# A change to a kernel

A Trainium2 kernel in raw Bass. Each change is traced through the code before it is run; then its result is given, and at the end why.

## The inputs

From the reference program:

~~~python
D_MODEL = 1024
BATCH = 1
SEQ = 1024
DEPTH = 2
DEC_BATCH = 8
DEC_SEQ = 4
PAST_LEN = 256
PAGE_SIZE = 128
N_META = 16
N_A_LAYERS = DEPTH // 2
N_B_LAYERS = DEPTH - N_A_LAYERS
CONV_WIDTH = 3
N_HEADS = 16
HEAD_DIM = D_MODEL // N_HEADS
ATTN_DIM = N_HEADS * HEAD_DIM
D_FF = 4 * D_MODEL
Q_BLOCK = 128
RMS_EPS = 1e-6
FORGET_BIAS = 3.0
NEG_INF = -1e30
kernel_name = "yoco_shortconv_fox_decoder_step"
_drawn_inputs = setup_inputs
def setup_inputs(seed: int = 0) -> dict:
    key = jax.random.key(seed)
    ks = jax.random.split(key, 26)
    f32 = jnp.float32
    n_pages = PAST_LEN // PAGE_SIZE
    n_used = DEC_BATCH * n_pages
    n_pool = (5 * n_used + 3) // 4
    def nrm(k, shape, scale):
        return scale * jax.random.normal(k, shape, f32)
    return {
        "x_prompt": nrm(ks[0], (BATCH, SEQ, D_MODEL), 1.0),
        "x_sample": nrm(ks[1], (DEC_BATCH, DEC_SEQ, D_MODEL), 1.0),
        "cache_k": nrm(ks[2], (n_pool, PAGE_SIZE, N_HEADS, HEAD_DIM), 1.0),
        "cache_v": nrm(ks[3], (n_pool, PAGE_SIZE, N_HEADS, HEAD_DIM), 1.0),
        "cache_logf": jax.nn.log_sigmoid(FORGET_BIAS + nrm(ks[4], (n_pool, PAGE_SIZE, N_HEADS), 1.0)),
        "state_conv": nrm(ks[5], (N_A_LAYERS, DEC_BATCH, CONV_WIDTH - 1, D_MODEL), 1.0),
        "page_table": jax.random.permutation(ks[6], n_pool)[:n_used].reshape(DEC_BATCH, n_pages).astype(jnp.int32),
        "meta_tokens": nrm(ks[7], (N_META, D_MODEL), 1.0),
        "norm_mix": 1.0 + nrm(ks[8], (DEPTH, D_MODEL), 0.02),
        "norm_mlp": 1.0 + nrm(ks[9], (DEPTH, D_MODEL), 0.02),
        "conv_w_in": nrm(ks[10], (N_A_LAYERS, D_MODEL, 3 * D_MODEL), D_MODEL ** -0.5),
        "conv_w": nrm(ks[11], (N_A_LAYERS, CONV_WIDTH, D_MODEL), CONV_WIDTH ** -0.5),
        "conv_w_out": nrm(ks[12], (N_A_LAYERS, D_MODEL, D_MODEL), D_MODEL ** -0.5),
        "norm_kv": 1.0 + nrm(ks[13], (D_MODEL,), 0.02),
        "w_kv": nrm(ks[14], (D_MODEL, 2 * ATTN_DIM), D_MODEL ** -0.5),
        "k_norm": 1.0 + nrm(ks[15], (HEAD_DIM,), 0.02),
        "w_f": nrm(ks[16], (D_MODEL, N_HEADS), 0.5 * D_MODEL ** -0.5),
        "b_f": FORGET_BIAS + nrm(ks[17], (N_HEADS,), 0.1),
        "w_q": nrm(ks[18], (N_B_LAYERS, D_MODEL, ATTN_DIM), D_MODEL ** -0.5),
        "q_norm": 1.0 + nrm(ks[19], (N_B_LAYERS, HEAD_DIM), 0.02),
        "w_o": nrm(ks[20], (N_B_LAYERS, ATTN_DIM, D_MODEL), ATTN_DIM ** -0.5),
        "mlp_w1": nrm(ks[21], (DEPTH, D_MODEL, D_FF), D_MODEL ** -0.5),
        "mlp_w2": nrm(ks[22], (DEPTH, D_FF, D_MODEL), D_FF ** -0.5),
    }
def setup_inputs(seed=0):
    import zlib
    import numpy as np
    out = dict(_drawn_inputs(seed))
    spreads = {}
    factors = {'norm_mlp': 2.736, 'norm_kv': 2.733, 'k_norm': 8.193, 'q_norm': 8.0, 'cache_logf': 16.632}
    for name, (base, spread) in spreads.items():
        noise = np.random.default_rng([zlib.crc32(name.encode()), seed]).standard_normal(out[name].shape)
        drawn = base * np.exp(spread * noise) if base else spread * noise
        out[name] = __import__('jax').numpy.asarray(drawn.astype(out[name].dtype))
    for name, factor in factors.items():
        out[name] = (out[name] * factor).astype(out[name].dtype)
    return out
~~~

## The kernel

This version passes the check below. Parts that the changes do not touch are left out, as marked.

~~~python
from contextlib import ExitStack
import numpy as np
import concourse.bass as bass
from concourse import mybir
F32 = mybir.dt.float32
F32R = mybir.dt.float32r
I32 = mybir.dt.int32
ALU = mybir.AluOpType
ACT = mybir.ActivationFunctionType
P = 128
D = 1024
KC = D // P
# ... lines 13 to 15 left out
DB, DQ = 8, 4
NS = DB * DQ
TOK = NPR + NS
# ... lines 19 to 21 left out
NH, HD = 16, 64
PAST, PAGE = 256, 128
NPAGE = PAST // PAGE
# ... lines 25 to 115 left out
HEADS = NH
# ... lines 117 to 155 left out
KEYS = PAST + NS
D_TURN, D_ROWS, D_OUT = 4, 5, 6
SLOT = 7
TURN_AT = [{0: 0, 2: 1, 4: 2, 5: 3}] + [{0: 0, 2: 1, 4: 2}] * (DB - 1)
def trunk(nc, a, out):
    ctx = ExitStack()
    with ctx:
# ... lines 163 to 170 left out
        ACC, _ = place("acc", [P, KC, T])
        hid0 = at[0]
        HH, hid1 = place("hid_hi", [P, KC, T], F32R)
        HL, _ = place("hid_lo", [P, KC, T], F32R)
# ... lines 175 to 181 left out
        KSS, o = place("k_sample_t", [P, KC, NS], offset=o)
# ... lines 183 to 188 left out
        assert staged <= o - 4 * KC * NS
        QS, _ = place("q_all", [P, KC, T], offset=hid1)
        IN, _ = place("tokens_in", [P, NT, D], offset=hid0)
# ... lines 192 to 194 left out
        WL, _ = place("w_lo", [P, 2, KC, P], F32R)
        IDR, _ = place("ident", [P, P], F32R)
# ... lines 197 to 199 left out
        MASK, _ = place("mask", [P, P], F32R, offset=ones0)
# ... lines 201 to 205 left out
        LF, _ = place("gate_logits", [NH, T])
        CST, cst1 = place("conv_states", [P, KC, DB * (CW - 1)], offset=lf0)
        UL, _ = place("conv_last", [P, KC, (DB + 1) * (CW - 1)], offset=cst1)
        VIN, _ = place("vectors_in", [N_VEC, P], offset=lf0 + 1088)
        att0 = at[0]
        XH, _ = place("x_hi", [P, KC, T], F32R)
        XL, _ = place("x_lo", [P, KC, T], F32R)
        R, _ = place("rms_inv", [P, T])
# ... lines 214 to 222 left out
        TRI, _ = place("token_rms_inv", [P, NT], offset=o)
        ot0 = at[0]
        OT, _ = place("out_tiles", [P, NT, P])
# ... lines 226 to 232 left out
        STI, _ = place("states_in", [DB * (CW - 1), D], offset=kw0)
        CO, _ = place("conv_out", [(DB + 1) * (CW - 1), D], offset=kw0)
        YO, _ = place("y_out", [P, NT, D], offset=att0)
        WFR, o = place("wf_raw", [P, KC, NH], offset=kwe)
        WFX, o = place("wf_hi_lo", [P, KC, 3 * NH], F32R, offset=o)
        BF, _ = place("b_f", [NH, 1], offset=att1)
        PTAB, o = place("page_ids", [1, DB * NPAGE], I32, offset=att1 + 32)
# ... lines 240 to 293 left out
        LFX, _ = place("gate_logits_lo", [NH, T], offset=hid1 + slot * 2)
        LT, _ = place("logf_tiles", [P, NT, NH], offset=hid1 + slot * 5)
        MASKF, _ = place("mask_f32", [P, P], offset=hid1 + slot * 5 + 1024)
# ... lines 297 to 311 left out
            def put(name, shape, dt=F32):
                t, where[0] = place(name, shape, dt, offset=where[0])
                assert where[0] <= att1, (name, where[0] - att1)
                return t
            return put, where
        put, prompt_end = areas(att0)
        VH = put("v_hi", [P, 2, NT, P], F32R)
        VL = put("v_lo", [P, 2, NT, P], F32R)
        PF = put("probs_f32", [P, 2, 768])
        PBH = put("probs_hi", [P, HI_RING, 768], F32R)
        PBL = put("probs_lo", [P, HI_RING, 768], F32R)
        PF8 = put("tail_f32", [P, 2, TAIL])
        P8H = put("tail_hi", [P, 2, TAIL], F32R)
        P8L = put("tail_lo", [P, 2, TAIL], F32R)
        INV = put("inv_sums", [P, NPR])
        OS = put("o_and_sums", [P, 2, NPR])
        SM = put("sums_spread", [65, 2, 16])
        SI = put("inv_spread", [65, 2, 16])
        late = prompt_end[0]
        VRAW = put("v_raw", [P, NT, P])
        for tiles, name in ((QA, "q_hi_ext2"), (CK, "k_hi_ext2")):
            tiles.append(put(name, [P, NPR], F32R))
        HQ = NH * DQ
        QBW = (2 * HQ + 2 * DQ) * KC + HQ + 2 * DQ
        put, decode_end = areas(att0)
        VPG = put("v_page", [P, NPAGE, D])
        KTH = put("k_t_hi", [P, KC, KEYS], F32R)
        KTL = put("k_t_lo", [P, KC, KEYS], F32R)
        VPH = put("v_page_hi", [P, NPAGE, D], F32R)
        VD = put("v_new_hi_hi_lo", [3 * NS, D], F32R)
        VN, _ = place("v_new", [3 * NS, D], offset=decode_end[0])
        VPL = put("v_page_lo", [P, NPAGE, D], F32R)
# ... lines 344 to 350 stand in the diff
        CSF = put("past_sums", [NH, DB * KEYS])
        CSH = put("sums_hi", [NH, KEYS], F32R)
        CSL = put("sums_lo", [NH, KEYS], F32R)
# ... lines 354 to 360 stand in the diff
        M4 = put("mask_new", [HQ, DQ])
        MB = put("mask_by_seq", [HQ, DB, NS])
        MBC = put("mask_row", [HQ, KEYS])
        DST = put("d_stats", [HQ, 3, 2])
        MW, _ = place("mask_wide", [HQ, NH, DQ], offset=heads0 + 128)
        put, early = areas(att1 - 4 * (2 * NPAGE * D + DB * NPAGE * NH))
        assert early[0] >= max(late_end[0], prompt_end[0]), (early[0], late_end[0], prompt_end[0])
        KPG = put("k_page", [P, 2, NPAGE, D])
        LPG = put("logf_page", [P, DB * NPAGE, NH])
        CS = CSF[:, :].rearrange("h (b k) -> h b k", b=DB)
        UP = T2[:, 0:CW - 1 + NPR]
        US = T2[:, CW - 1 + NPR:CW - 1 + NPR + DB * (DQ + CW - 1)].rearrange("p (b t) -> p b t", b=DB)
        PS = ctx.enter_context(nc.psum_tensor("ps", [P, 8, 512], F32))
        def banks(x):
            return x.rearrange("p (g w) -> p g w", g=G)
        def sem(name):
            return ctx.enter_context(nc.semaphore(name))
        in_loaded = [sem(f"in_loaded{t}") for t in range(NT)]
        vec_loaded, gate_w_loaded, dx_done = sem("vec_loaded"), sem("gate_w_loaded"), sem("dx_done")
        w_loaded = [sem("w_loaded0"), sem("w_loaded1")]
        w_hi, w_lo = sem("w_hi"), sem("w_lo")
        unit_done, unit_read = sem("unit_done"), sem("unit_read")
        aux_done, aux_read = sem("aux_done"), sem("aux_read")
        const_ready, zero_ready, heads_zero = sem("const_ready"), sem("zero_ready"), sem("heads_zero")
        x_free = sem("x_free")
        x_hi, x_lo, x_sq, x_ssq = sem("x_hi"), sem("x_lo"), sem("x_sq"), sem("x_ssq")
# ... lines 387 to 400 left out
        conv_stored = sem("conv_stored")
        st_hi, st_lo, ks_kept = sem("st_hi"), sem("st_lo"), sem("ks_kept")
        st_kept = [sem("st_kept0"), sem("st_kept1")]
        z_sq, z_hi, z_lo, z_inv, z_fin = sem("z_sq"), sem("z_hi"), sem("z_lo"), sem("z_inv"), sem("z_fin")
        kv_stored = sem("kv_stored")
        gate_hi, gate_lo = sem("gate_hi"), sem("gate_lo")
        bf_loaded, gate_step, gate_act = sem("bf_loaded"), sem("gate_step"), sem("gate_act")
        logf_stored, c_stored = sem("logf_stored"), sem("c_stored")
        lt_kept = sem("lt_kept")
        p_const, p_round, ext_ready, p_wide = sem("p_const"), sem("p_round"), sem("ext_ready"), sem("p_wide")
        h_loaded = [sem(f"h_loaded{i}") for i in range(SETS)]
        x_loaded, sm_loaded, inv_stored, inv_loaded = (
            [sem(f"{x}{i}") for i in range(2)]
            for x in ("x_loaded", "sm_loaded", "inv_stored", "inv_loaded"))
        v_loaded, v_hi, v_lo = sem("v_loaded"), sem("v_hi"), sem("v_lo")
        mx_done, red_done, nm_ready, nm_kept = sem("mx_done"), sem("red_done"), sem("nm_ready"), sem("nm_kept")
        st_done, e_done, h_done, l_done = sem("st_done"), sem("e_done"), sem("h_done"), sem("l_done")
        pv_done, acc_free = sem("pv_done"), sem("acc_free")
        m_init, v_zero, vo_ones, inv_done, o_fin = sem("m_init"), sem("v_zero"), sem("vo_ones"), sem("inv_done"), sem("o_fin")
        ids_loaded, lp_loaded, vn_loaded = sem("ids_loaded"), sem("lp_loaded"), sem("vn_loaded")
        dk_loaded, dv_loaded = [sem(f"dk_loaded{i}") for i in range(2)], sem("dv_loaded")
        d_const, d_mask, d_sums, ex_ready = sem("d_const"), sem("d_mask"), sem("d_sums"), sem("ex_ready")
        kn_hi, kn_lo, vn_hi, vn_lo = sem("kn_hi"), sem("kn_lo"), sem("vn_hi"), sem("vn_lo")
        past_done, past_kept, mb_ready = sem("past_done"), sem("past_kept"), sem("mb_ready")
        dt_done, dt_hi, dt_used = sem("dt_done"), sem("dt_hi"), sem("dt_used")
        qc_hi, qc_lo, dv_hi, dv_lo = sem("qc_hi"), sem("qc_lo"), sem("dv_hi"), sem("dv_lo")
# ... lines 427 to 432 stand in the diff
            if not isinstance(value, (int, np.integer)) or value > 0:
                eng.wait_ge(s, value)
        wait_value = {}
        def ge_apart(eng, s, value):
            if not isinstance(value, (int, np.integer)):
                if eng not in wait_value:
                    wait_value[eng] = eng.alloc_register("wait_value")
                eng.reg_add(wait_value[eng], value, 0)
                eng.wait_ge(const_ready, 1)
                eng.wait_ge(s, wait_value[eng])
            else:
                ge(eng, s, value)
        def sides(t):
            return 128 * t, min(128, TOK - 128 * t)
        pe, act, dve, pool, sp = nc.tensor, nc.scalar, nc.vector, nc.gpsimd, nc.sync
        def ax_in(t, c):
            return AX_IN + 2 * t + c + (2 if t >= VEC_AT else 0)
        def bank_in(n):
            return 4 + n % 4
        def load_unit(w, row0, col0, c, i=0, stride=2):
            u = c + stride * i
            ge_apart(sp, w_lo, u - 1)
            src = w.rearrange("(k p) n -> p k n", p=P)[:, row0:row0 + KC, bass.ds(col0, P)] \
                if isinstance(row0, int) else \
                w.rearrange("(k p) n -> p k n", p=P)[:, bass.ds(row0, KC), bass.ds(col0, P)]
            sp.dma_start(RAW[:, c % 2], src).then_inc(w_loaded[c % 2], 16)
# ... lines 459 to 465 left out
        def cut_unit(c, i=0, stride=2):
# ... lines 467 to 470 left out
            dve.tensor_tensor(WL[:, s], RAW[:, s], WH[:, s].bitcast(F32), ALU.subtract).then_inc(w_lo, 1)
# ... lines 472 to 493 left out
        def residual_lo(split, m):
            dve.wait_ge(x_hi, 8 * SPLIT_AT[split] + m + 1)
            dve.scalar_tensor_tensor(XL[:, m], ACC[:, m], vecs[:, bass.ds(SPLITS[split] + m, 1)],
                                     XH[:, m].bitcast(F32), ALU.mult, ALU.subtract).then_inc(x_lo, 1)
# ... lines 498 to 500 left out
        def rms_split_lo(s):
            dve.wait_ge(ssq_hi, s)
            dve.tensor_tensor(T2R[:, :], T2[:, 0:T], T1R[:, :].bitcast(F32), ALU.subtract).then_inc(ssq_lo, 1)
        def column_sums(first, weights, wait, hi=None, groups=range(G)):
# ... lines 505 to 602 left out
        def a_cut(B, n):
# ... lines 604 to 606 left out
            dve.tensor_tensor(flat(SL[n]), flat(W_SRC[n]), flat(SH[n]).bitcast(F32), ALU.subtract).then_inc(a_lo, 1)
        def a_sums(B, x):
            a11, a12, a21, a22 = (flat(RAWA[q]) for q in ("a11", "a12", "a21", "a22"))
            if x == 1:
                dve.wait_ge(a_loaded[1], 32 * B + 32)
                dve.tensor_tensor(flat(S1F), a21, a22, ALU.add).then_inc(a_sum, 1)
            elif x == 2:
                dve.wait_ge(a_loaded[0], 32 * B + 32)
                dve.wait_ge(a_sum, 4 * B + 1)
                dve.tensor_tensor(a21, a21, a11, ALU.subtract).then_inc(a_sum, 1)
            elif x == 3:
                dve.wait_ge(a_sum, 4 * B + 2)
                dve.tensor_tensor(flat(S2F), a21, a22, ALU.add).then_inc(a_sum, 1)
            else:
                dve.wait_ge(a_sum, 4 * B + 3)
                dve.tensor_tensor(flat(S4F), a12, flat(S2F), ALU.subtract).then_inc(a_sum, 1)
# ... lines 623 to 714 left out
        def op_lo(n, pieces, raw):
            dve.tensor_tensor(h_flat(pieces[1], n), h_flat(raw, n), h_flat(pieces[0], n).bitcast(F32), ALU.subtract)               .then_inc(second_lo, 1)
# ... lines 717 to 734 left out
        def hidden_sum(l, g, x):
# ... lines 736 to 753 left out
            dve.tensor_tensor(t[to], t[p], t[q], ALU.subtract).then_inc(h_sum, 1)
        def weight_sum(l, g, x):
# ... lines 756 to 758 left out
            if x == 1:
                dve.wait_ge(w_in["C"], weights_in(l, g, "C"))
                dve.wait_ge(w_in["D"], weights_in(l, g, "D"))
                to, p, q, op = "E", "C", "D", ALU.add
            elif x == 2:
                dve.wait_ge(w_in["A"], weights_in(l, g, "A"))
                to, p, q, op = "C", "C", "A", ALU.subtract
            elif x == 3:
                if g:
                    dve.wait_ge(down_done, steps_done(l, STEPS * (g - 1) + 4))
                to, p, q, op = "F", "C", "D", ALU.add
            else:
# ... lines 771 to 773 left out
                to, p, q, op = "G", "B", "F", ALU.subtract
            dve.tensor_tensor(t[to], t[p], t[q], op).then_inc(w_sum, 1)
        def second_add(l, i):
# ... lines 777 to 786 left out
            for to in targets:
                mm = dve.tensor_tensor(two(to), pair(PAIRS2[l][i]), two(to), ALU.add)
# ... lines 789 to 794 left out
        def add_u(l, m0, h):
            dve.wait_ge(down_read, second_at(l, NP2 - 5, 3))
            to = ACC[:, m0:m0 + KC // 2, HALF * h:HALF * h + HALF]
            dve.tensor_tensor(to, to, U[:, :, :], ALU.add).then_inc(w_sum, 1)
        def plain_add(l, m):
# ... lines 800 to 802 left out
            dve.tensor_tensor(x, PS[:, b:b + 4, 0:QW], x, ALU.add).then_inc(down_read, 2)
        def x_first(k):
            dve.tensor_tensor(XOF[1][:, k], half(ACC[:, k], 1), half(ACC[:, k], 0), ALU.subtract).then_inc(w_sum, 1)
# ... lines 806 to 819 left out
        def u_sum(B, x):
# ... lines 821 to 839 left out
            dve.tensor_tensor(two(to), pair(p), two(other), ALU.add).then_inc(m_read, 1)
# ... lines 841 to 887 left out
        def reduce_max(h, u):
# ... lines 889 to 899 left out
            else:
                i, a, b = x
                to = NMX[:, i - 1, 1 + a // 512:2 + a // 512]
                if b == max_rows(i)[0] + P:
# ... lines 904 to 906 left out
                    dve.tensor_tensor_reduce(out=MASKED_ROW[n][:, 0:b - a], in0=PS[:, bank, 0:b - a],
                                             in1=WIDE_MASK[n][:, 512 - (b - a):512], scale=1.0, scalar=-3e38,
                                             op0=ALU.add, op1=ALU.max, accum_out=to).then_inc(red_done, 1)
# ... lines 910 to 926 left out
        def logits(t):
            h, g = divmod(t, NG)
            if h == HEADS:
# ... lines 930 to 970 left out
        def probs_lo(t):
# ... lines 972 to 976 left out
            dve.tensor_tensor(PBL[:, t % HI_RING, 0:nb * w], PF[:, t % 2, 0:nb * w],
                              PBH[:, t % HI_RING, 0:nb * w].bitcast(F32), ALU.subtract).then_inc(l_done, 1)
            if g == NG - 1:
                dve.tensor_tensor(P8L[0:TAIL, h % 2], PF8[0:TAIL, h % 2], P8H[0:TAIL, h % 2].bitcast(F32),
                                  ALU.subtract).then_inc(l_done, 1)
# ... lines 982 to 989 left out
        def values_lo(h):
# ... lines 991 to 993 left out
            dve.tensor_tensor(VL[:, hh, :, own], v_raw(m)[:, :, own], VH[:, hh, :, own].bitcast(F32), ALU.subtract)\
# ... lines 995 to 1055 left out
        def q_blocks(low, hh):
            w, first = 2 * HQ + 2 * DQ, HQ * low + DQ * hh
# ... lines 1058 to 1065 left out
        def d_keys_lo(b, x):
            dve.wait_ge(dt_hi, 4 * b + x + 1)
            dve.tensor_tensor(KTL[d_part(x)], ps_turned(), KTH[d_part(x)].bitcast(F32), ALU.subtract).then_inc(dt_used, 1)
# ... lines 1069 to 1074 left out
        def d_queries_lo(b):
            dve.wait_ge(qc_hi, 3 * (b + 1))
            for hh in range(2):
                dve.tensor_tensor(q_blocks(1, hh), d_queries(b, hh), q_blocks(0, hh).bitcast(F32), ALU.subtract)\
                   .then_inc(qc_lo, 1)
            dve.scalar_tensor_tensor(CSL[:, :], CS[:, b], -1.0 / SCALE, CSH[:, :].bitcast(F32),
                                     ALU.mult, ALU.subtract).then_inc(qc_lo, 1)
        def d_logits(b):
# ... lines 1083 to 1088 left out
            out = PS[0:HQ, D_ROWS, 0:KEYS]
            pairs = PS[0:2 * HQ, D_ROWS, 0:KEYS]
            for m in range(KC):
                both = QB2[:, 2 * HQ * m:2 * HQ * m + 2 * HQ]
                if m < KC - 1:
                    pe.matmul(pairs, both, KTH[:, m], start=(m == 0), stop=False)
                pe.matmul(out, both[:, 0:HQ], KTL[:, m], start=False, stop=False)
            pe.matmul(out, EX[:, :], CSH[:, :], start=False, stop=False)
            pe.matmul(out, EX[:, :], CSL[:, :], start=False, stop=False)
            pe.matmul(pairs, both, KTH[:, KC - 1], start=False, stop=True).then_inc(ds_done, 1)
        def d_cross(b):
            act.wait_ge(ds_done, b + 1)
            ge(act, ds_used, b)
            act.activation(SX[:, :], PS[HQ:2 * HQ, D_ROWS, 0:KEYS], ACT.Copy).then_inc(dx_done, 1)
        def d_max(b):
# ... lines 1104 to 1108 left out
            dve.tensor_tensor(MBX[:, :], MBC[:, :], SX[:, :], ALU.add).then_inc(dx_done, 1)
            dve.wait_ge(dx_done, 2 * b + 2)
            dve.tensor_tensor_reduce(out=SD[:, 0:KEYS], in0=PS[0:HQ, D_ROWS, 0:KEYS], in1=MBX[:, :], scale=-SCALE,
                                     scalar=3e38, op0=ALU.add, op1=ALU.min, accum_out=DST[:, 0, c:c + 1])\
               .then_inc(ds_used, 1)
        def d_exp(b):
            c = b % 2
            act.wait_ge(ds_used, b + 1)
            act.activation(SD[:, 0:KEYS], SD[:, 0:KEYS], ACT.Exp, scale=-1.0, bias=DST[:, 0, c:c + 1],
                           accum_out=DST[:, 1, c:c + 1]).then_inc(de_done, 1)
        def d_norm(b):
            c = b % 2
            dve.wait_ge(de_done, b + 1)
            dve.reciprocal(DST[:, 2, c:c + 1], DST[:, 1, c:c + 1]).then_inc(dn_done, 1)
            dve.wait_ge(dn_done, 4 * b + 1)
            dve.tensor_scalar(SD[:, KEYS:KEYS + NS], SD[:, PAST:KEYS], DST[:, 2, c:c + 1], None, ALU.mult).then_inc(dn_done, 1)
            dve.tensor_scalar(SD[:, KEYS + NS:KEYS + 2 * NS], SD[:, PAST:KEYS], DST[:, 2, c:c + 1], None, ALU.mult)\
               .then_inc(dn_done, 1)
            dve.wait_ge(dn_done, 4 * b + 3)
            dve.tensor_scalar(SD[:, 0:KEYS], SD[:, 0:KEYS], DST[:, 2, c:c + 1], None, ALU.mult).then_inc(dn_done, 1)
        def ps_probs():
            return PS[:, D_ROWS, KEYS:KEYS + (NPAGE + 1) * HQ]
        def d_turn_probs(b):
            ge(pe, dp_used, 2 * b)
            pe.wait_ge(dn_done, 4 * b + 4)
            for g in range(NPAGE + 1):
                keys = min(P, KEYS + 2 * NS - P * g)
                mm = pe.transpose(PS[0:keys, D_ROWS, KEYS + HQ * g:KEYS + HQ * g + HQ], SD[:, P * g:P * g + keys],
                                  ident[0:HQ, 0:HQ])
            mm.then_inc(dp_done, 1)
# ... lines 1139 to 1151 stand in the diff
            ge(act, dw_done, 2 * b)
            act.activation(VPH[:, :, :], VPG[:, :, :], ACT.Copy).then_inc(dv_hi, 1)
        def d_values_lo(b, g=None):
            dve.wait_ge(dv_hi, b + 1)
            dve.wait_ge(vn_lo, 1)
            pages = slice(0, NPAGE) if g is None else slice(g, g + 1)
            dve.tensor_tensor(VPL[:, pages, :], VPG[:, pages, :], VPH[:, pages, :].bitcast(F32), ALU.subtract)\
               .then_inc(dv_lo, NPAGE if g is None else 1)
        def d_weigh(b, h):
            if h == 0:
                if b == 0:
                    pe.wait_ge(acc_free, 3 * HEADS)
                    pe.wait_ge(vn_lo, 1)
                pe.wait_ge(dv_lo, NPAGE * (b + 1))
# ... lines 1166 to 1181 stand in the diff
            ge(pe, do_used, 4 * b)
            for m in range(KC):
                mm = pe.transpose(PS[:, D_TURN, HQ * m:HQ * m + HQ], OD[:, P * m:P * m + P], ident[0:HQ, 0:HQ])
            mm.then_inc(do_done, 1)
        def d_output(b):
            act.wait_ge(do_done, b + 1)
            w = HQ + 2 * DQ
            for hh in range(2):
                for m0, m1 in ((0, KC - 1), (KC - 1, KC)):
                    half = slice(HD * hh, HD * hh + HD)
                    src = PS[half, D_TURN, w * m0 + DQ * hh:w * (m1 - 1) + DQ * hh + DQ] if m1 - m0 == 1 else \
                        PS[half, D_TURN, DQ * hh:DQ * hh + w * (KC - 1)].rearrange("p (m x) -> p m x", x=w)[:, :, 0:DQ]
                    to = QS[half, m0, NPR + DQ * b:NPR + DQ * b + DQ] if m1 - m0 == 1 else \
                        QS[half, m0:m1, NPR + DQ * b:NPR + DQ * b + DQ]
                    act.activation(to, src, ACT.Copy).then_inc(do_used, 1)
        def o_split_hi(m):
            act.wait_ge(st_done, NG * HEADS)
            act.wait_ge(o_fin, 2 * m + 2)
            act.activation(HH[:, m, 0:2 * GW], QS[:, m, 0:2 * GW], ACT.Copy).then_inc(o_hi, 1)
        def o_split_lo(m):
            dve.wait_ge(o_hi, m + 1)
            dve.tensor_tensor(HL[:, m, 0:2 * GW], QS[:, m, 0:2 * GW], HH[:, m, 0:2 * GW].bitcast(F32), ALU.subtract)\
               .then_inc(o_lo, 1)
        def o_rest_hi(m):
            act.wait_ge(o_fin, HEADS)
            act.activation(HH[:, m, 2 * GW:NPR], QS[:, m, 2 * GW:NPR], ACT.Copy).then_inc(rest_hi, 1)
        def o_rest_lo(m):
            dve.wait_ge(rest_hi, m + 1)
            dve.tensor_tensor(HL[:, m, 2 * GW:NPR], QS[:, m, 2 * GW:NPR], HH[:, m, 2 * GW:NPR].bitcast(F32),
                              ALU.subtract).then_inc(rest_lo, 1)
# ... lines 1212 to 1218 left out
        def attention_loaders(stage_out):
# ... lines 1220 to 1246 left out
            def load_inverse(h):
                m, hh = head(h)
                own, _ = halves(hh)
                sp.wait_ge(inv_done, h + 1)
                sp.dma_start(inv_rows[h].rearrange("(p x) -> p x", x=16), SI[:, hh]).then_inc(inv_stored[hh], 16)
                sp.wait_ge(inv_stored[hh], 16 * (m + 1))
                ge(sp, o_fin, h - 1)
                sp.dma_start(INV[own, :], inv_rows[h:h + 1].to_broadcast([HD, NPR])).then_inc(inv_loaded[hh], 16)
# ... lines 1255 to 1271 left out
            def load_pages(cache, to, index, done, pages=range(NPAGE)):
# ... lines 1273 to 1277 left out
            def load_k(b, pages=range(NPAGE)):
                ge(sp, dt_done, 4 * (b - 1))
                load_pages(a["cache_k"], KPG[:, b % 2], NPAGE * b, dk_loaded[b % 2], pages)
            def load_v_pages(b):
                ge(sp, dv_lo, NPAGE * b)
                load_pages(a["cache_v"], VPG, NPAGE * b, dv_loaded)
# ... lines 1284 to 1287 left out
            def load_o(n):
                load_unit(a["w_o"][0], 0, P * (n % KC), U_O + n)
            def prompt_loads():
                for h in range(HEADS):
                    if h:
                        if h + 1 < HEADS:
                            load_cross(h + 1)
                        if h + 2 < HEADS:
                            load_head(h + 2)
                        spread_sums(h - 1)
                        load_inverse(h - 1)
                    if h % 2 == 0 and h + 2 < HEADS:
                        load_v(h // 2 + 1)
                    if h == 3:
                        stage_out(2 * KC - 2)
                    if h == 6:
                        stage_out(2 * KC - 1)
                    if h == 7:
                        sp.wait_ge(st_kept[0], 32 * KC)
                        sp.wait_ge(st_kept[1], 32 * KC)
                    if 7 <= h < 7 + DB * NPAGE // 2:
                        load_logf(2 * h - 14)
                        load_logf(2 * h - 13)
                    if 8 <= h < 8 + 2 * NPAGE:
                        load_k((h - 8) // NPAGE, [(h - 8) % NPAGE])
                spread_sums(HEADS - 1)
                sp.wait_ge(pv_done, NG * HEADS)
# ... lines 1315 to 1322 stand in the diff
                    if n + 1 < DB:
                        load_k(n + 1)
                    load_v_pages(n)
                    load_o(n + 3)
            return load_head, load_cross, attention_loads
        def extend(n):
            pool.memset(CK[n][EXT].bitcast(F32), 0.0).then_inc(ext_ready, 1)
            pool.wait_ge(ext_ready, 4 * n + 1)
            pool.memset(QA[n][EXT].bitcast(F32), 0.0).then_inc(ext_ready, 1)
            pool.wait_ge(ext_ready, 4 * n + 2)
            pool.memset(CK[n][HD:HD + 1].bitcast(F32), 1.0).then_inc(ext_ready, 1)
            pool.wait_ge(ext_ready, 4 * n + 3)
            pool.memset(QA[n][HD:HD + 3].bitcast(F32), 1.0).then_inc(ext_ready, 1)
            pool.wait_ge(ext_ready, 4 * n + 4)
        def wide_mask(n):
            pool.memset(WIDE_MASK[n][:, :], 0.0).then_inc(p_const, 1)
            pool.wait_ge(p_const, 3 + n)
            pool.affine_select(out=WIDE_MASK[n][:, :], in_=WIDE_MASK[n][:, :], compare_op=ALU.is_ge, fill=MASKED,
                               base=512 - P, pattern=[[-1, 512]], channel_multiplier=1).then_inc(p_wide, 1)
        def attention_pool():
            pool.wait_ge(unit_done, U_K)
            pool.wait_ge(x_ssq, 16)
            extend(0)
            pool.memset(MASKF[:, :], 0.0).then_inc(p_const, 1)
            pool.wait_ge(p_const, 1)
            pool.affine_select(out=MASKF[:, :], in_=MASKF[:, :], compare_op=ALU.is_ge, fill=MASKED, base=0,
                               pattern=[[-1, P]], channel_multiplier=1).then_inc(p_const, 1)
# ... lines 1350 to 1365 left out
            pool.wait_ge(v_lo, HEADS)
            pool.wait_ge(st_done, NG * (HEADS - 1))
# ... lines 1368 to 1371 left out
            pool.affine_select(out=EXF[:, :], in_=EXF[:, :], compare_op=ALU.is_ge, fill=0.0, base=0,
                               pattern=[[1, HQ]], channel_multiplier=-DQ).then_inc(d_const, 1)
# ... lines 1374 to 1376 left out
            pool.affine_select(out=EXF[:, :], in_=EXF[:, :], compare_op=ALU.is_ge, fill=0.0, base=DQ - 1,
                               pattern=[[-1, HQ]], channel_multiplier=DQ).then_inc(d_const, 1)
# ... lines 1379 to 1384 left out
        def attention_scalar(square, root, inverse, stage_hi):
# ... lines 1386 to 1390 left out
            for t in range(2, NG * HEADS):
# ... lines 1392 to 1396 left out
                if 0 <= h < HEADS - 1 and g in SHIFT_AT:
                    keep_shift(h + 1, SHIFT_AT[g])
                if 0 < h < HEADS - 1 and g == 0:
                    keep_shift(h, "C")
                elif h == HEADS - 2 and g == NG - 1:
# ... lines 1402 to 1411 left out
                    square(U_Q, KC - 1, 1)
                if t == 2 * NG + 3:
                    act.wait_ge(red_done, N_RED)
                    stage_hi(2 * KC - 2, QS[:, KC - 2, 0:NPR])
                if t == 3 * NG + 3:
                    round_unit(U_O + 1)
                if t == NG * (NORM_HEAD + G) + 3:
                    inverse(AX_Q + 3 * KC)
                if t == NG * (NORM_HEAD + G + 1) + 3:
                    stage_hi(2 * KC - 1, QS[:, KC - 1, 0:NPR])
                h, g = divmod(t, NG)
                if g == 2 and h < HEADS - 1:
                    values_hi(h + 1)
                if h == HEADS - 1 and g in (2, 4):
                    past_copy(g - 2)
                    past_copy(g - 1)
            for m in range(3):
                o_split_hi(m)
            keep_chunk(HEADS - 1, len(CHUNKS) - 1)
            act.wait_ge(pv_done, NG * HEADS)
            d_keys_hi(0, 0)
            o_split_hi(3)
            act.activation(KTH[:, :, PAST:KEYS], KSS[:, :, :], ACT.Copy).then_inc(kn_hi, 1)
            d_queries_hi(0)
            for x in range(1, 4):
                d_keys_hi(0, x)
# ... lines 1438 to 1449 stand in the diff
                    d_keys_hi(n, 1)
                d_probs_hi(n - 1)
                d_keys_hi(n, 2)
                d_keys_hi(n, 3)
                d_queries_hi(n)
                if n <= 4:
                    round_unit(U_O + n + 1)
                d_keep(n - 1)
                d_values_hi(n)
                d_output(n - 1)
                if 4 < n < DB - 1:
                    round_unit(U_O + n + 1)
                d_cross(n)
                if n < DB - 1:
                    d_keys_hi(n + 1, 0)
                d_exp(n)
                for m in range(2 * n - 2, min(2 * n, KC)):
                    o_rest_hi(m)
            d_probs_hi(DB - 1)
            round_unit(U_O + DB)
            d_keep(DB - 1)
            d_output(DB - 1)
            act.wait_ge(do_used, 4 * DB)
            act.activation(HH[:, :, NPR:T], QS[:, :, NPR:T], ACT.Copy).then_inc(rest_hi, 1)
            round_unit(U_O + DB + 1)
        def past_copy(g):
# ... lines 1476 to 1490 left out
        def attention_vector(head_lo, head_fin, stage_lo):
# ... lines 1492 to 1494 left out
            for t in range(NG * HEADS):
                h, g = divmod(t, NG)
                if t + 1 < NG * HEADS:
                    probs_lo(t + 1)
                if h + 1 < HEADS:
# ... lines 1500 to 1515 left out
                if t == NG * (NORM_HEAD + G) + 5:
                    dve.wait_ge(st_kept[0], 32 * KC)
                    head_fin(2 * KC - 1, 1, G_QN, QS[:, KC - 1])
                if t == NG * (NORM_HEAD + G + 1) + 5:
                    stage_lo(2 * KC - 1, QS[:, KC - 1, 0:NPR])
                if h and g == 4:
                    invert_sums(h - 1)
                if h and g == 7 and h < HEADS - 1:
                    divide(h - 1)
                if h == HEADS - 1:
                    if g == 1:
                        mask_rows()
                    if g == 4:
                        past_scan(0)
            for m in range(3):
                o_split_lo(m)
            dve.wait_ge(st_done, NG * HEADS)
            dve.memset(ones[:, :].bitcast(F32), 1.0).then_inc(const_ready, 1)
            d_keys_lo(0, 0)
            o_split_lo(3)
            dve.wait_ge(kn_hi, 1)
            dve.tensor_tensor(KTL[:, :, PAST:KEYS], KSS[:, :, :], KTH[:, :, PAST:KEYS].bitcast(F32),
                              ALU.subtract).then_inc(kn_lo, 1)
            d_queries_lo(0)
            invert_sums(HEADS - 1)
            for x in range(1, 4):
                d_keys_lo(0, x)
# ... lines 1543 to 1555 stand in the diff
            for n in range(1, DB):
                if n > 1:
                    d_keys_lo(n, 1)
                d_probs_lo(n - 1)
                if n == 1:
                    past_scan(1)
                d_keys_lo(n, 2)
                d_keys_lo(n, 3)
                d_queries_lo(n)
# ... lines 1565 to 1570 stand in the diff
                    cut_unit(U_O + n + 1)
                d_max(n)
                if n < DB - 1:
                    d_keys_lo(n + 1, 0)
                d_norm(n)
                for m in range(2 * n - 2, min(2 * n, KC)):
                    o_rest_lo(m)
                if n < DB - 1:
                    past_scan(n + 1)
# ... lines 1580 to 1585 stand in the diff
            add_prompt(DB - 1)
            cut_unit(U_O + DB + 1)
        def tail_ones():
            for hh in range(2):
                _, other = halves(hh)
                dve.memset(VH[:, hh, NT - 1, other].bitcast(F32), 0.0).then_inc(v_zero, 1)
            dve.memset(P8H[:, :, :].bitcast(F32), 0.0).then_inc(v_zero, 1)
            dve.memset(P8L[:, :, :].bitcast(F32), 0.0).then_inc(v_zero, 1)
            dve.wait_ge(v_zero, 6)
            for hh in range(2):
                _, other = halves(hh)
                dve.memset(VH[0:LASTP, hh, NT - 1, other].bitcast(F32), 1.0).then_inc(v_zero, 1)
        def mask_rows():
            dve.wait_ge(d_const, 11)
            dve.tensor_reduce(M4[:, :], MW[:, :, :].rearrange("r h j -> r j h"), mybir.AxisListType.X, ALU.add)\
               .then_inc(d_mask, 1)
            dve.wait_ge(d_mask, 1)
            for b in range(DB):
                dve.tensor_copy(MB[:, b, DQ * b:DQ * b + DQ], M4[:, :]).then_inc(d_mask, 1)
        def past_scan(b):
            dve.wait_ge(past_kept, 6)
            dve.tensor_tensor_scan(CS[:, b], heads1[0:NH, 0:1].bitcast(F32).to_broadcast([NH, KEYS]), CS[:, b],
                                   0.0, ALU.mult, ALU.add).then_inc(d_sums, 1)
        def add_prompt(n):
            dve.wait_ge(unit_done, U_O + n + 1)
            s = n % 2
            dve.tensor_tensor(banks(ACC[:, n])[:, 0:2], PS[:, 2 * s:2 * s + 2, 0:GW], banks(ACC[:, n])[:, 0:2], ALU.add)\
# ... lines 1613 to 1628 left out
        def uses_of(h, g):
            last_shift = NUSE - 1
            uses = [(h + 1, u) for u in uses_at(h)[g]] if h + 1 < HEADS else []
            if g == NG - 1 and NORM_HEAD <= h < NORM_HEAD + G:
                return uses + [h - NORM_HEAD]
            if g == 0 and 0 < h < HEADS - 1:
                return [(h, last_shift)] + uses
            if g == NG - 1 and h == HEADS - 2:
# ... lines 1637 to 1641 left out
        def attention_tensor():
# ... lines 1643 to 1646 left out
            for t in range(NG * HEADS):
                h, g = divmod(t, NG)
                if h == HEADS - 1 and g in (0, 2):
# ... lines 1650 to 1675 left out
        def past_turn(g):
            if g == 0:
                pe.wait_ge(lp_loaded, 16 * DB * NPAGE)
                pe.wait_ge(red_done, N_RED * HEADS)
                pe.wait_ge(nm_kept, N_SH * HEADS)
# ... lines 1681 to 1871 left out
        def _(scalar):
# ... lines 1873 to 2113 left out
            act.activation(LT[:, 0:NT - 1], PS[:, b, 0:NH * (NT - 1)].rearrange("p (t h) -> p t h", h=NH),
                           ACT.Copy).then_inc(lt_kept, 1)
            act.activation(LT[0:LAST, NT - 1], PS[0:LAST, b, NH * (NT - 1):NH * NT], ACT.Copy)\
               .then_inc(aux_read, 1)
            act.wait_ge(lt_kept, 1)
# ... lines 2119 to 2150 left out
        def _(vector):
# ... lines 2152 to 2160 left out
            def token_squares(t):
# ... lines 2162 to 2164 left out
                dve.tensor_tensor_reduce(out=T1[0:rows, 0:D], in0=IN[0:rows, t], in1=IN[0:rows, t], scale=1.0,
                                         scalar=0.0, op0=ALU.mult, op1=ALU.add, accum_out=TSQ[0:rows, t:t + 1])\
# ... lines 2167 to 2183 left out
            def hid_lo_of(n, j):
                dve.wait_ge(hid_hi, n + 1)
                dve.tensor_tensor(HL[:, j], T1[:, :], HH[:, j].bitcast(F32), ALU.subtract).then_inc(hid_lo, 1)
            T1P, T1S = T1[:, 0:NPR], T1[:, NPR:TOK].rearrange("p (b t) -> p b t", b=DB)
            RP, RS = R[:, 0:NPR], R[:, NPR:TOK].rearrange("p (b t) -> p b t", b=DB)
            def mixer(i, first=False):
                for m2 in range(2):
# ... lines 2191 to 2209 left out
                    for j in range(CW):
# ... lines 2211 to 2214 left out
                        for to, x in src:
                            if j == 0:
                                dve.tensor_scalar(to, x, tap, None, ALU.mult).then_inc(conv_step, 1)
                            else:
                                dve.scalar_tensor_tensor(to, x, tap, to, ALU.mult, ALU.add)\
# ... lines 2220 to 2229 left out
            def add_residual(c, i, m):
                u = c + 2 * i
                dve.wait_ge(unit_done, u + 1)
                dve.tensor_tensor(banks(ACC[:, m]), result(c), banks(ACC[:, m]), ALU.add).then_inc(unit_read, 1)
            def add_squares(f, m):
                dve.wait_ge(x_sq, (KC - 1) * f + m)
                dve.wait_ge(x_ssq, KC * f + m)
                dve.tensor_tensor(T2[:, 0:T], T2[:, 0:T], KW[:, m % 2], ALU.add).then_inc(x_ssq, 1)
            def gain(l, m):
                return vecs[:, SPLITS[F_SPLIT[l]] + m:SPLITS[F_SPLIT[l]] + m + 1]
            def norm_sum(l, m):
# ... lines 2241 to 2243 left out
                dve.tensor_tensor(T2[:, 0:T], T2[:, 0:T], T1[:, :], ALU.add).then_inc(x_ssq, 1)
            def x_first_lo(l, k):
                dve.wait_ge(xo_hi, 16 * l + k + 1)
                dve.scalar_tensor_tensor(XOL[1][:, k], XOF[1][:, k], gain(l, k), XOH[1][:, k].bitcast(F32), ALU.mult,
                                         ALU.subtract).then_inc(xo_lo, 1)
            def x_third(l, k):
                dve.wait_ge(xo_f32, 4 * l + k + 1)
                dve.scalar_tensor_tensor(XOF[4][:, k], half(ACC[:, k], 1), gain(l, k), XOF[4][:, k], ALU.mult, ALU.subtract)\
                   .then_inc(xo_sum, 1)
            def x_second(l, k):
                dve.wait_ge(xo_sum, 12 * l + k + 1)
                dve.scalar_tensor_tensor(XOF[3][:, k], half(ACC[:, k], 0), gain(l, k), XOF[4][:, k], ALU.mult, ALU.subtract)\
                   .then_inc(xo_sum, 1)
            def x_fourth(l, k):
                dve.wait_ge(xo_sum, 12 * l + 4 + k + 1)
                dve.scalar_tensor_tensor(XOF[5][:, k], half(ACC[:, 4 + k], 0), gain(l, 4 + k), XOF[3][:, k], ALU.mult,
                                         ALU.subtract).then_inc(xo_sum, 1)
            def x_sum_lo(l, i, n, k):
# ... lines 2262 to 2266 left out
                dve.tensor_tensor(XOL[n][:, k], XOF[n][:, k], XOH[n][:, k].bitcast(F32), ALU.subtract).then_inc(xo_lo, 1)
# ... lines 2268 to 2276 left out
            def plain_hidden_lo(l):
                dve.wait_ge(second_hi, NHI * l + 3)
                dve.tensor_tensor(HPL[:, :, :], HP[:, :, :], HPH[:, :, :].bitcast(F32), ALU.subtract).then_inc(second_lo, 1)
            def plain_weight_lo(l):
                dve.wait_ge(second_hi, NHI * l + 4)
                dve.tensor_tensor(W2PL[:, :, :], W2P[:, :, :], W2PH[:, :, :].bitcast(F32), ALU.subtract).then_inc(second_lo, 1)
# ... lines 2283 to 2428 left out
            dve.tensor_tensor(WFX[:, :, 2 * NH:3 * NH], WFR[:, :, :], WFX[:, :, 0:NH].bitcast(F32), ALU.subtract)\
# ... lines 2430 to 2433 left out
            def head_lo(u0, n, par):
                dve.wait_ge(z_sq, n + 1)
                dve.wait_ge(z_hi, n + 1)
                dve.tensor_tensor(SQ[u0][par][1][:, :], SQ[u0][par][0][:, :], T2R[:, :].bitcast(F32), ALU.subtract)\
# ... lines 2438 to 2442 left out
            def stage_lo(n, src):
                dve.wait_ge(st_hi, n + 1)
                staged_free(dve, n)
                dve.tensor_tensor(STL[staged_in(n)][:, :], src, STH[staged_in(n)][:, :].bitcast(F32), ALU.subtract)\
# ... lines 2447 to 2478 left out
            dve.tensor_tensor(LF[:, :], LF[:, :], LFX[:, :], ALU.add).then_inc(gate_lo, 1)
# ... lines 2480 to 2482 left out
            dve.tensor_scalar(Z[:, :], Z[:, :], BF[:, 0:1], None, ALU.add).then_inc(gate_step, 1)
# ... lines 2484 to 2486 left out
            dve.tensor_scalar(ZU[:, :], ZE[:, :], 1.0, None, ALU.add).then_inc(gate_step, 1)
            dve.wait_ge(gate_act, 2)
            dve.scalar_tensor_tensor(ZU[:, :], ZU[:, :], 1.0, ZE[:, :], ALU.subtract, ALU.subtract)\
               .then_inc(gate_step, 1)
            dve.wait_ge(gate_step, 5)
            dve.tensor_tensor(LF[:, :], LF[:, :], ZU[:, :], ALU.subtract).then_inc(gate_step, 1)
            dve.wait_ge(gate_step, 6)
            dve.scalar_tensor_tensor(LF[:, :], Z[:, :], 0.0, LF[:, :], ALU.min, ALU.subtract).then_inc(gate_step, 1)
# ... lines 2495 to 2501 left out
            dve.tensor_tensor_scan(C8[:, :], heads1[0:NH, 0:1].bitcast(F32).to_broadcast([NH, NPR]), LF[:, 0:NPR],
                                   0.0, ALU.mult, ALU.add).then_inc(gate_step, 1)
# ... lines 2504 to 2508 left out
            dve.tensor_tensor(CL8[:, :], C8[:, :], CH8[:, :].bitcast(F32), ALU.subtract).then_inc(gate_step, 1)
# ... lines 2510 to 2549 left out
            for m in range(KC):
                dve.wait_ge(unit_done, U_OS + m + 1)
                dve.tensor_tensor(ACC[:, m, 2 * GW:T], PS[:, G * (m % 2), 0:GW], ACC[:, m, 2 * GW:T], ALU.add)\
# ... lines 2553 to 2739 left out
~~~

## The check

Each version is built for the chip and then run in the instruction-level simulator with its race detector on. The run must end, and the outputs must be finite and agree with the reference within bounds. A version can fail by a data race, a semaphore race, a deadlock, NaN or inf, wrong values, a read of memory that it has not written, or a refusal by the build. The simulator fills memory that was never written with NaN and refuses most reads of bytes that still belong to an earlier tile.

## Change 1, to the kernel above

~~~diff
--- before.py
+++ after.py
@@ -344,7 +344,7 @@
         SX = put("d_cross", [HQ, KEYS])
         MBX = put("mask_and_cross", [HQ, KEYS])
         OD = put("d_out", [HQ, D])
-        DPL = put("d_probs_t_lo", [P, NPAGE, HQ], F32R)
+        DPN = put("d_probs_t_new", [P, HQ], F32R)
         assert decode_end[0] <= late, (decode_end[0], late)
         put, late_end = areas(late)
         QB2 = put("q_blocks_hi_lo", [P, QBW], F32R)
@@ -354,7 +354,7 @@
         WIDE_MASK.append(place("mask_wide_next", [P, 512], offset=late_end[0] - 8 * KEYS)[0])
         MASKED_ROW.append(place("masked_next", [P, 512], offset=late_end[0])[0])
         assert late_end[0] - 8 * KEYS >= prompt_end[0]
-        DPH = put("d_probs_t_hi", [P, NPAGE + 1, HQ], F32R)
+        DPT = put("d_probs_t_hi_lo", [P, NPAGE, 2 * HQ], F32R)
         SD = put("d_probs", [HQ, KEYS + 2 * NS])
         EX = put("expand", [NH, HQ], F32R)
         EXF = put("expand_f32", [NH, HQ])
@@ -427,6 +427,7 @@
         ds_done, ds_used, de_done, dn_done = sem("ds_done"), sem("ds_used"), sem("de_done"), sem("dn_done")
         dp_done, dp_hi, dp_used = sem("dp_done"), sem("dp_hi"), sem("dp_used")
         dw_done, dw_kept, do_done, do_used = sem("dw_done"), sem("dw_kept"), sem("do_done"), sem("do_used")
+        dw_cross = lt_kept
         o_hi, o_lo, rest_hi, rest_lo = sem("o_hi"), sem("o_lo"), sem("rest_hi"), sem("rest_lo")
         y_stored = sem("y_stored")
         def ge(eng, s, value):
@@ -1139,13 +1140,15 @@
         def d_probs_hi(b):
             act.wait_ge(dp_done, b + 1)
             ge(act, dw_done, 2 * b)
-            act.activation(DPH[:, :, :].rearrange("p g r -> p (g r)"), ps_probs(), ACT.Copy).then_inc(dp_hi, 1)
+            act.activation(DPT[:, :, 0:HQ], ps_probs()[:, 0:NPAGE * HQ].rearrange("p (g r) -> p g r", r=HQ), ACT.Copy)\
+               .then_inc(dp_hi, 1)
+            act.activation(DPN[:, :], ps_probs()[:, NPAGE * HQ:], ACT.Copy).then_inc(dp_hi, 1)
         def d_probs_lo(b):
-            dve.wait_ge(dp_hi, b + 1)
-            dve.tensor_tensor(DPL[:, :, :].rearrange("p g r -> p (g r)"), ps_probs()[:, 0:NPAGE * HQ],
-                              DPH[:, 0:NPAGE, :].rearrange("p g r -> p (g r)").bitcast(F32), ALU.subtract)\
-               .then_inc(dp_used, 1)
-            low = DPH[NS:2 * NS, NPAGE, :]
+            dve.wait_ge(dp_hi, 2 * b + 1)
+            dve.tensor_tensor(DPT[:, :, HQ:2 * HQ], ps_probs()[:, 0:NPAGE * HQ].rearrange("p (g r) -> p g r", r=HQ),
+                              DPT[:, :, 0:HQ].bitcast(F32), ALU.subtract).then_inc(dp_used, 1)
+            low = DPN[NS:2 * NS, :]
+            dve.wait_ge(dp_hi, 2 * b + 2)
             dve.tensor_tensor(low, ps_probs()[NS:2 * NS, NPAGE * HQ:], low.bitcast(F32), ALU.subtract).then_inc(dp_used, 1)
         def d_values_hi(b):
             act.wait_ge(dv_loaded, 32 * (b + 1))
@@ -1166,16 +1169,22 @@
                 pe.wait_ge(dp_used, 2 * b + 2)
                 ge(pe, dw_kept, 2 * b)
             f = slice(512 * h, 512 * h + 512)
-            for g in range(NPAGE):
-                for n in range(3):
-                    pe.matmul(PS[0:HQ, D_OUT + h, :], (DPL if n == 1 else DPH)[:, g], (VPL if n == 2 else VPH)[:, g, f],
-                              start=(g == 0 and n == 0), stop=False)
-            pe.matmul(PS[0:HQ, D_OUT + h, :], DPH[0:3 * NS, NPAGE], VD[:, f], start=False, stop=True).then_inc(dw_done, 1)
+            out, pairs = PS[0:HQ, D_OUT + h, :], PS[0:2 * HQ, D_OUT + h, :]
+            pe.matmul(pairs, DPT[:, 0], VPH[:, 0, f], start=True, stop=False)
+            pe.matmul(out, DPT[:, 0, 0:HQ], VPL[:, 0, f], start=False, stop=False)
+            pe.matmul(out, DPT[:, 1, 0:HQ], VPL[:, 1, f], start=False, stop=False)
+            pe.matmul(out, DPN[0:3 * NS, :], VD[:, f], start=False, stop=False)
+            pe.matmul(pairs, DPT[:, 1], VPH[:, 1, f], start=False, stop=True).then_inc(dw_done, 1)
         def d_keep(b):
             ge(act, do_done, b)
             for h in range(2):
                 act.wait_ge(dw_done, 2 * b + h + 1)
-                act.activation(OD[:, 512 * h:512 * h + 512], PS[0:HQ, D_OUT + h, :], ACT.Copy).then_inc(dw_kept, 1)
+                act.activation(OD[:, 512 * h:512 * h + 512], PS[HQ:2 * HQ, D_OUT + h, :], ACT.Copy).then_inc(dw_cross, 1)
+        def d_sum(b):
+            for h in range(2):
+                dve.wait_ge(dw_cross, 1 + 2 * b + h + 1)
+                x = OD[:, 512 * h:512 * h + 512]
+                dve.tensor_tensor(x, PS[0:HQ, D_OUT + h, :], x, ALU.add).then_inc(dw_kept, 1)
         def d_turn_out(b):
             pe.wait_ge(dw_kept, 2 * b + 2)
             pe.wait_ge(dt_used, 4 * min(b + 2, DB))
@@ -1315,8 +1324,8 @@
                 for x in range(3):
                     sp.dma_start(VN[NS * x:NS * x + NS, :], out["v_sample"].rearrange("b t h d -> (b t) (h d)"))\
                       .then_inc(vn_loaded, 16)
+                load_inverse(HEADS - 1)
                 load_v_pages(0)
-                load_inverse(HEADS - 1)
                 load_o(2)
                 load_o(3)
                 for n in range(1, DB):
@@ -1438,12 +1447,12 @@
                 o_split_hi(3 + x)
             act.wait_ge(vn_loaded, 48)
             act.activation(VD[:, :], VN[:, :], ACT.Copy).then_inc(vn_hi, 1)
-            d_values_hi(0)
             act.wait_ge(kn_lo, 1)
             o_split_hi(KC - 1)
             d_cross(0)
             d_keys_hi(1, 0)
             d_exp(0)
+            d_values_hi(0)
             d_keys_hi(1, 1)
             for n in range(1, DB):
                 if n > 1:
@@ -1543,13 +1552,13 @@
                 o_split_lo(3 + x)
             divide(HEADS - 2)
             divide(HEADS - 1)
-            dve.wait_ge(vn_hi, 1)
-            low = VD[2 * NS:3 * NS, :]
-            dve.tensor_tensor(low, VN[2 * NS:3 * NS, :], low.bitcast(F32), ALU.subtract).then_inc(vn_lo, 1)
             o_split_lo(KC - 1)
             d_max(0)
             d_keys_lo(1, 0)
             d_norm(0)
+            dve.wait_ge(vn_hi, 1)
+            low = VD[2 * NS:3 * NS, :]
+            dve.tensor_tensor(low, VN[2 * NS:3 * NS, :], low.bitcast(F32), ALU.subtract).then_inc(vn_lo, 1)
             d_values_lo(0, 0)
             d_keys_lo(1, 1)
             d_values_lo(0, 1)
@@ -1565,6 +1574,7 @@
                 if n <= 4:
                     add_prompt(n - 1)
                     cut_unit(U_O + n + 1)
+                d_sum(n - 1)
                 d_values_lo(n)
                 if 4 < n < DB - 1:
                     add_prompt(n - 1)
@@ -1580,6 +1590,7 @@
             d_probs_lo(DB - 1)
             add_prompt(DB - 2)
             cut_unit(U_O + DB)
+            d_sum(DB - 1)
             dve.wait_ge(rest_hi, KC + 1)
             dve.tensor_tensor(HL[:, :, NPR:T], QS[:, :, NPR:T], HH[:, :, NPR:T].bitcast(F32), ALU.subtract)\
                .then_inc(rest_lo, 1)
~~~

### Trace

1. The diff, hunk by hunk.
 - `DPL` [P,2,64] (512 B per partition, decode area) becomes `DPN` [P,64] (256 B).
 - `DPH` [P,3,64] (768 B, late area) becomes `DPT` [P,2,128] (1024 B).
 - `dw_cross = lt_kept` gives a semaphore a second name.
 - `d_probs_hi` makes two ACT copies, with two `dp_hi` increments per sequence. `d_probs_lo` waits `2 * b + 1`, then `2 * b + 2`.
 - `d_weigh` issues five matmuls into banks 6 and 7, two of them 128 rows tall.
 - `d_keep` copies rows 64..127 into `OD` and increments `dw_cross`. The new `d_sum` on DVE adds rows 0..63 and increments `dw_kept`.
 - SP issues `load_inverse(HEADS - 1)` before `load_v_pages(0)`.
 - ACT moves `d_values_hi(0)` after `d_exp(0)`. DVE moves the `VD` subtraction after `d_norm(0)`.
 - DVE gains `d_sum(n - 1)` in the loop and `d_sum(DB - 1)` after it.

2. Space. The decode area shrinks by 256 B, so `assert decode_end[0] <= late` only loosens. The late area grows by 256 B against `assert early[0] >= max(late_end[0], prompt_end[0])`. `att1` and several `place` calls are left out, so no total can be formed; the growth is small. `MASKED_ROW` starts where `DPT` starts and spans 2048 B. `DPT` plus `SD` spans 1024 + 1408 = 2432 B, against 2176 B before, so the overlay still ends before `EX`.

3. Does the new product equal the old one? `DPT[:, g]` holds the high part in columns 0..63 and the low part in 64..127. Rows 0..63 collect hi·VPH for both pages, hi·VPL for both pages and the new-key term. Rows 64..127 collect lo·VPH for both pages. Their sum is the three old products plus the new-key term. The first matmul has `start=True` on all 128 rows, so its zero region is the whole bank in four quadrants, as the Trainium skill's PSUM page describes. Every later matmul adds where the bit is set. The width is 512 fp32, one bank. The values agree.

4. Who writes the operands first? Columns 0..63 of `DPT` come from the ACT copy, 64..127 from the DVE subtraction, and `DPN` from the second ACT copy. DVE then replaces `DPN[32:64]` by its low part. The matmul uses `DPN[0:96]`, which the third transpose block covers: keys = min(128, 288 + 64 − 256) = 96. PE waits `dp_used >= 2 * b + 2`, after both subtractions, and the second of these follows `dp_hi >= 2 * b + 2`. For b = 0 the counts are 1, 2 and 2; for b = 3 they are 7, 8 and 8; for b = 7 they are 15, 16 and 16. Reuse is held by `ge(act, dw_done, 2 * b)`, and the increment now rides on the last matmul of each half. The tensor engine page says matmuls complete in program order, so this closes.

5. Does splitting `dp_hi` let two engines into one bank? `ps_probs()` lies wholly in bank 5. After the first increment DVE may read columns 288..415 while ACT's next instruction reads 416..479, on the same partitions. No wait orders those two reads: ACT does not stop, and DVE needs only `2 * b + 1`. Both are reads with disjoint columns, and their destinations `DPT` low and `DPN` are disjoint, so there is no ordinary data race and no value depends on the order. The PSUM page nevertheless says that two engines reading one bank and quadrant at once raise a collision on silicon. The old code had ACT finish first. This is a real hazard on the chip. Whether the simulator's detector counts two reads as a bank conflict is not shown, so it stays open.

6. `d_keep` and `d_sum`. ACT waits `dw_done`, reads rows 64..127 of bank 6 + h and writes `OD` on partitions 0..63, the same partition shift as `d_cross`. DVE then waits `1 + 2 * b + h + 1`. The visible `lt_kept` increment is one, on the `LT` copy, followed by `act.wait_ge(lt_kept, 1)`. For b = 0 the two copies bring the count to 2 and 3, and the waits are 2 and 3. For b = 3 they are 8 and 9; for b = 7 they are 16 and 17. Both producers are on ACT, in order. Each half of `d_sum` follows ACT on its own bank, and `d_sum` has one PSUM and one SBUF input, which is legal for DVE.

7. `OD` and the banks over iterations. ACT overwrites `OD` only after `ge(act, do_done, b)`, which follows the transposes of b − 1. These waited `dw_kept >= 2 * b`, now DVE's completion. `d_weigh(b)` waits `dw_kept` 2b, so both the ACT and DVE reads of the bank are finished. The first use waits `acc_free >= 3 * HEADS`. This closes.

8. Moved first values. `VN` occupies 4096 B at the start of the 8192 B `VPL`, so the earlier `SX` and `MBX` writes do not touch it. `d_values_lo` waits `vn_lo`, and DVE's read of `VN` is before that increment. ACT's read precedes `vn_hi`. `d_weigh(0)` waits both `vn_lo` and `dv_lo`, so later production is covered.

9. Can the reorder deadlock at the start? `load_inverse(15)` needs `inv_done` 16 from `invert_sums(HEADS - 1)`, which DVE reaches before `divide(HEADS - 1)`, and `o_fin` 14 from the loop's divides 0..13. Neither needs V pages. DVE runs `d_max(0)`, `d_keys_lo(1, 0)`, `d_norm(0)` and then the `VD` low part. ACT has issued `VD`, `d_cross(0)`, `d_keys_hi(1, 0)` and `d_exp(0)` before it waits for the pages. The printed waits form no cycle.

10. Can `d_sum` deadlock the loop? PE's `d_turn_out(n - 1)` now needs DVE. For n ≤ 4 DVE first runs `add_prompt(n - 1)`, which waits `unit_done >= U_O + n`. A cycle would need PE to run that output unit after `d_turn_out(n - 1)`. PE's order is left out. The printed side shows unit U_O + n − 1 cut one iteration before (at n = 2, unit U_O + 1 comes before the loop's own cut of U_O + 3), so its weights are ready early. For n = 5 and 6 `add_prompt` comes after `d_sum`. At the end ACT's `d_keep(7)` precedes `d_output(7)`, and `d_sum(7)` precedes the `rest_hi` wait. No printed cycle appears.

11. SP in the loop. `load_v_pages(n)` waits `dv_lo` 2n, met by the previous iteration's `d_values_lo`. ACT's `d_values_hi(n)` waits only that load, before `d_output(n - 1)`. This closes.

12. Weighing. The arithmetic, counts, partition ranges and buffer reuse agree. The riskiest new access is the in-place `OD` sum, closed by `dve.wait_ge(dw_cross, 1 + 2 * b + h + 1)` and `pe.wait_ge(dw_kept, 2 * b + 2)`. The first remaining hazard is the unordered pair of reads in bank 5, possible in every sequence, with B as the likeliest failure. The unseen PE order ranks second. Since no write is unordered in the printed lines, a pass is the modest favourite.

Verdict before the run: it passes the check (chance of passing: 57 in 100).

### Result

The version failed with a data race.

~~~text
PsumBankConflict: PSUM bank conflict (core 0): DVE READ(ps) and the earlier Activation READ(ps) both use PSUM bank 5, partitions 0-31, and nothing orders them: the earlier instruction is Activation instruction #1091 and engine DVE is only synchronized with Activation instructions through #1090.
Prior Instruction I-4140 : ACT Activation out=[dt.float32r@d_probs_t_new_224_set:[[64, 128], [1, 64]]] in=[dt.float32@ps_set+2976:[[4096, 128], [1, 64]], 0, 1, 0] func=ActivationFunctionType.Copy  update:S[dp_hi]++1
Current Instruction I-8038 : DVE TensorTensor wait:S[dp_hi]>=1 out=[dt.float32r@d_probs_t_hi_lo_231_set+64:[[256, 128], [128, 2], [1, 64]]] in=[dt.float32@ps_set+2848:[[4096, 128], [1, 128]], dt.float32@d_probs_t_hi_lo_231_set:[[256, 128], [128, 2], [1, 64]]] op=AluOpType.subtract  update:S[dp_used]++1
~~~

## Why change 1 failed

Another version passed the same check. Against the failing version:

~~~diff
--- before.py
+++ after.py
@@ -1144,11 +1144,10 @@
                .then_inc(dp_hi, 1)
             act.activation(DPN[:, :], ps_probs()[:, NPAGE * HQ:], ACT.Copy).then_inc(dp_hi, 1)
         def d_probs_lo(b):
-            dve.wait_ge(dp_hi, 2 * b + 1)
+            dve.wait_ge(dp_hi, 2 * b + 2)
             dve.tensor_tensor(DPT[:, :, HQ:2 * HQ], ps_probs()[:, 0:NPAGE * HQ].rearrange("p (g r) -> p g r", r=HQ),
                               DPT[:, :, 0:HQ].bitcast(F32), ALU.subtract).then_inc(dp_used, 1)
             low = DPN[NS:2 * NS, :]
-            dve.wait_ge(dp_hi, 2 * b + 2)
             dve.tensor_tensor(low, ps_probs()[NS:2 * NS, NPAGE * HQ:], low.bitcast(F32), ALU.subtract).then_inc(dp_used, 1)
         def d_values_hi(b):
             act.wait_ge(dv_loaded, 32 * (b + 1))
~~~

The change splits the copy out of `ps_probs()` into two ACT instructions, each with `.then_inc(dp_hi, 1)`. The first reads columns 288 to 415 of bank 5 (`D_ROWS`), the second columns 416 to 479. `d_probs_lo` waits only `dve.wait_ge(dp_hi, 2 * b + 1)` before its first subtraction, which also reads columns 288 to 415 of bank 5. That wait covers the first copy and not the second.

The message shows exactly this: the DVE TensorTensor waits `S[dp_hi]>=1`, and the unordered earlier instruction is the ACT copy into `d_probs_t_new`, reading `ps_set+2976`. DVE is synchronized only through #1090, one short of #1091. The printed offsets differ by 2976 − 2848 = 128 columns, so the words are disjoint; the bank and the partitions are what clash.

The rule is in the message and on the PSUM page of the Trainium skill: two engines may not access one bank and quadrant at once, reads against reads included.

The repair makes the first wait `2 * b + 2` and drops the later one, so both ACT reads have completed before DVE touches the bank. That cures the hazard. A run on a chip would go wrong if the reads overlap in time: the skill reports `PSUM_COLLISION`, status 1004, and wrong data for colliding readers, disjoint columns included. This kernel on a chip: not run.

The trace in hindsight. Step 5 found the exact pair: bank 5, DVE free to read after `2 * b + 1`, ACT's second copy still unordered. It then left the matter open, because the detector's treatment of two reads "is not shown", and step 12 let "no write is unordered" carry the forecast to a pass. That treated a bank conflict as though it needed a write. The PSUM page says the opposite in plain words. The two `dp_hi` increments beside the wait of `2 * b + 1` were enough to decide the case.

Step 5's remark that there is "no ordinary data race" is true of the bytes but did not answer the question asked. Step 12 called the hazard merely possible; what the check reports is the missing order, whatever the timing.

The `OD` sum, which step 12 ranked as the riskiest new access, stands unchanged in the passing version.

Two smaller slips did not bear on the result. Step 10 says that unit U_O + n − 1 is cut one iteration before; since iteration n cuts `U_O + n + 1`, it is two. Step 11 says that `d_values_hi(n)` waits only its load; it also has `ge(act, dw_done, 2 * b)`, which `d_keep(n - 1)` has already met on ACT.

To carry over. When one PSUM evacuation is split into several instructions on one engine, check that another engine's first access to that bank and quadrant waits for the last of them, even if every access is a read of disjoint columns.
